# HGRN2 recurrence and gated short convolution as one parallel hybrid block

A Trainium2 kernel in Tile, and a series of changes to it. Each change is traced through the code, then its result is given.

The kernel computes the value projection in two loops of `v_mms`, then fourteen `pair` calls, each a seven-product Winograd scheme over float32r high and low parts (84 counted matmuls). `Stream` counts matmuls issued through `pe.mm`, and `pe.later` places side work (row norms, `scores`, `combine`, conv norms) between them. PE and SP keep program order under `tc.manual_schedule`, while ScalarE, VectorE and GpSimd work is placed by the scheduler, which also adds every semaphore. Weights pass through the six-slot pools `hip` and `lop`, row-norm transposes and weight differences through the two-slot `pst`, head and norm results through the two-slot `psb`, and pair products through four single-slot PSUM banks. The output loop adds the residual, takes row norms and stores the result.

## The reference

~~~python
import jax, jax.numpy as jnp
from jax import lax
import numpy as np
D_MODEL = 1024
BATCH = 1
SEQ = 1024
DEPTH = 1
CHUNK = 64
D_MIX = D_MODEL
D_HGRN = D_MIX // 2
D_CONV = D_MIX - D_HGRN
HGRN_HEAD_DIM = 128
HGRN_HEADS = D_HGRN // HGRN_HEAD_DIM
CONV_WIDTH = 3
CONV_GROUPS = 8
EPS = 1e-6
IN_COLS = 4 * D_HGRN + 4 * D_CONV
kernel_name = "hgrn2_shortconv_parallel_hybrid"
def rmsnorm(x, g):
    xf = x.astype(jnp.float32)
    y = xf * lax.rsqrt(jnp.mean(xf * xf, axis=-1, keepdims=True) + EPS)
    return (y * g.astype(jnp.float32)).astype(x.dtype)
def grouped_rmsnorm(x, g, n_groups):
    bsz, s, w = x.shape
    xf = x.astype(jnp.float32).reshape(bsz, s, n_groups, w // n_groups)
    y = xf * lax.rsqrt(jnp.mean(xf * xf, axis=-1, keepdims=True) + EPS)
    return (y.reshape(bsz, s, w) * g.astype(jnp.float32)).astype(x.dtype)
def hgrn2_chunkwise(q, log_f, k, v):
    bsz, s, h, dk = q.shape
    dv = v.shape[-1]
    nc = s // CHUNK
    def split(t):
        return t.reshape(bsz, nc, CHUNK, h, t.shape[-1]).transpose(0, 3, 1, 2, 4)
    q, log_f, k, v = (split(t).astype(jnp.float32) for t in (q, log_f, k, v))
    b = jnp.cumsum(log_f, axis=3)
    g = b[..., -1:, :]
    q_dec = q * jnp.exp(b)
    k_inv = k * jnp.exp(-b)
    k_end = k * jnp.exp(g - b)
    causal = jnp.tril(jnp.ones((CHUNK, CHUNK), dtype=bool))
    scores = jnp.einsum('bhnck,bhnsk->bhncs', q_dec, k_inv)
    scores = jnp.where(causal, scores, 0.0)
    o_intra = jnp.einsum('bhncs,bhnsv->bhncv', scores, v)
    chunk_update = jnp.einsum('bhnsk,bhnsv->bhnkv', k_end, v)
    chunk_decay = jnp.exp(g[..., 0, :])
    def step(state, inp):
        dec, upd = inp
        return dec[..., None] * state + upd, state
    s0 = jnp.zeros((bsz, h, dk, dv), jnp.float32)
    _, s_before = lax.scan(step, s0, (jnp.moveaxis(chunk_decay, 2, 0),
                                      jnp.moveaxis(chunk_update, 2, 0)))
    s_before = jnp.moveaxis(s_before, 0, 2)
    o_inter = jnp.einsum('bhnck,bhnkv->bhncv', q_dec, s_before)
    o = o_intra + o_inter
    return o.transpose(0, 2, 3, 1, 4).reshape(bsz, s, h, dv)
def causal_depthwise_conv(u, w):
    c = u.shape[-1]
    return lax.conv_general_dilated(
        u, w.astype(u.dtype)[:, None, :], window_strides=(1,),
        padding=[(CONV_WIDTH - 1, 0)],
        dimension_numbers=('NWC', 'WIO', 'NWC'), feature_group_count=c)
def setup_inputs(seed: int = 0) -> dict:
    key = jax.random.key(seed)
    ks = jax.random.split(key, 9)
    f32 = jnp.float32
    x = jax.random.normal(ks[0], (BATCH, SEQ, D_MODEL), f32)
    norm_gain = 1.0 + 0.02 * jax.random.normal(ks[1], (DEPTH, D_MODEL), f32)
    w_in = jax.random.normal(ks[2], (DEPTH, D_MODEL, IN_COLS), f32) * D_MODEL ** -0.5
    lb_logits = 1.0 + 0.1 * jax.random.normal(ks[3], (DEPTH + 1, D_HGRN), f32)
    conv_w = jax.random.normal(ks[4], (DEPTH, CONV_WIDTH, D_CONV), f32) * CONV_WIDTH ** -0.5
    hgrn_norm_gain = 1.0 + 0.02 * jax.random.normal(ks[5], (DEPTH, D_HGRN), f32)
    conv_norm_gain = 1.0 + 0.02 * jax.random.normal(ks[6], (DEPTH, D_CONV), f32)
    w_out = jax.random.normal(ks[7], (DEPTH, D_MIX, D_MODEL), f32) * D_MIX ** -0.5
    final_norm_gain = 1.0 + 0.02 * jax.random.normal(ks[8], (D_MODEL,), f32)
    return {"x": x, "norm_gain": norm_gain, "w_in": w_in, "lb_logits": lb_logits,
            "conv_w": conv_w, "hgrn_norm_gain": hgrn_norm_gain,
            "conv_norm_gain": conv_norm_gain, "w_out": w_out,
            "final_norm_gain": final_norm_gain}
def reference(x, norm_gain, w_in, lb_logits, conv_w, hgrn_norm_gain,
              conv_norm_gain, w_out, final_norm_gain):
    bsz, s, _ = x.shape
    lower_bounds = jnp.cumsum(jax.nn.softmax(lb_logits.astype(jnp.float32), axis=0), axis=0)
    splits = [D_HGRN, 2 * D_HGRN, 3 * D_HGRN, 4 * D_HGRN,
              4 * D_HGRN + D_CONV, 4 * D_HGRN + 2 * D_CONV, 4 * D_HGRN + 3 * D_CONV]
    for l in range(DEPTH):
        h = rmsnorm(x, norm_gain[l])
        proj = jnp.einsum('bsd,dc->bsc', h, w_in[l])
        q, f_logit, i_in, z_a, u, gate_b, gate_c, z_b = jnp.split(proj, splits, axis=-1)
        lb = lower_bounds[l]
        f = lb + (1.0 - lb) * jax.nn.sigmoid(f_logit.astype(jnp.float32))
        log_f = jnp.log(f)
        k = 1.0 - f
        hs = (bsz, s, HGRN_HEADS, HGRN_HEAD_DIM)
        o_a = hgrn2_chunkwise(q.reshape(hs), log_f.reshape(hs), k.reshape(hs), i_in.reshape(hs))
        o_a = grouped_rmsnorm(o_a.reshape(bsz, s, D_HGRN).astype(x.dtype),
                              hgrn_norm_gain[l], HGRN_HEADS)
        o_a = o_a * jax.nn.silu(z_a)
        y_b = gate_b * causal_depthwise_conv(gate_c * u, conv_w[l])
        o_b = grouped_rmsnorm(y_b, conv_norm_gain[l], CONV_GROUPS) * jax.nn.silu(z_b)
        mixed = jnp.concatenate([o_a, o_b], axis=-1)
        x = x + jnp.einsum('bsc,cd->bsd', mixed, w_out[l])
    return rmsnorm(x, final_norm_gain)
_drawn_inputs = setup_inputs
def setup_inputs(seed=0):
    import zlib
    import numpy as np
    out = dict(_drawn_inputs(seed))
    spreads = {}
    factors = {}
    for name, (base, spread) in spreads.items():
        noise = np.random.default_rng([zlib.crc32(name.encode()), seed]).standard_normal(out[name].shape)
        drawn = base * np.exp(spread * noise) if base else spread * noise
        out[name] = __import__('jax').numpy.asarray(drawn.astype(out[name].dtype))
    for name, factor in factors.items():
        out[name] = (out[name] * factor).astype(out[name].dtype)
    return out
~~~

## The kernel

This version passes the check below.

~~~python
import heapq
from contextlib import ExitStack
import concourse.bass as bass
import concourse.tile as tile
from concourse import mybir
from concourse.masks import make_identity
from concourse._compat import with_exitstack
F32 = mybir.dt.float32
F32R = mybir.dt.float32r
I32 = mybir.dt.int32
AF = mybir.ActivationFunctionType
ALU = mybir.AluOpType
PSUM = bass.MemoryType.PSUM
P = 128
D = 1024
S = 1024
NK = D // P
NT = S // P
W = 512
NH = 4
CH = 64
EPS = 1e-6
NWARM = 8
STEP = 18
NLAG = 36
AHEAD = 200
TLAG = 6
C_NG, C_HLB, C_CW, C_CG, C_HG = 0, 8, 16, 28, 32
NCOL = 36
A11, A12, A22, S1, S2, S3, S4 = range(7)
OPERAND = {"M1": (A11, "B11"), "M2": (A12, "B21"), "M3": (S4, "B22"), "M4": (A22, "T4"), "M5": (S1, "T1"),
           "M6": (S2, "T2"), "M7": (S3, "T3")}
ORDER = ["M1", "M5", "M2", "M6", "M3", "M4", "M7"]
ORDER0 = ["M1", "M2", "M5", "M4", "M6", "M3", "M7"]
class Stream:
    def __init__(self, nc):
        self.T, self.n, self.heap, self.seq = nc.tensor, 0, [], 0
    def mm(self, *args, **kw):
        self.T.matmul(*args, **kw)
        self.n += 1
        if self.heap and self.heap[0][0] <= self.n:
            heapq.heappop(self.heap)[2]()
    def later(self, delay, fn):
        heapq.heappush(self.heap, (self.n + delay, self.seq, fn))
        self.seq += 1
    def flush(self):
        while self.heap:
            heapq.heappop(self.heap)[2]()
@with_exitstack
def hybrid_block(ctx: ExitStack, tc: tile.TileContext, xT, x, wv, wpair, wout, cols, fgain, out):
    nc = tc.nc
    A, V, G, T = nc.scalar, nc.vector, nc.gpsimd, nc.tensor
    const = ctx.enter_context(tc.tile_pool(name="const", bufs=1))
    hip = ctx.enter_context(tc.tile_pool(name="hip", bufs=6))
    lop = ctx.enter_context(tc.tile_pool(name="lop", bufs=6))
    rawp = ctx.enter_context(tc.tile_pool(name="rawp", bufs=4))
    tmp = ctx.enter_context(tc.tile_pool(name="tmp", bufs=8))
    qk = ctx.enter_context(tc.tile_pool(name="qk", bufs=2))
    sm = ctx.enter_context(tc.tile_pool(name="sm", bufs=2))
    dram = ctx.enter_context(tc.tile_pool(name="dram", bufs=2, space=bass.MemoryType.DRAM))
    psa = ctx.enter_context(tc.tile_pool(name="psa", bufs=1, space=PSUM))
    psb = ctx.enter_context(tc.tile_pool(name="psb", bufs=2, space=PSUM))
    pst = ctx.enter_context(tc.tile_pool(name="pst", bufs=2, space=PSUM))
    ctx.enter_context(tc.manual_schedule(engines={mybir.EngineType.PE, mybir.EngineType.SP}))
    pe = Stream(nc)
    BUFS = {"tmp": 8, "keep": 4, "cn": 3}
    def t512(name, tag="tmp"):
        return tmp.tile([P, W], F32, tag=tag, name=name, bufs=BUFS[tag])
    def bank_a(i, name):
        return psa.tile([P, W], F32, tag=f"ps{i}", name=name)
    def f32(ap):
        return ap.bitcast(F32)
    XH = const.tile([P, 7, 4, W], F32R, name="XH")
    XL = const.tile([P, 7, 4, W], F32R, name="XL")
    rst = const.tile([P, NT], F32, name="rst")
    vo = const.tile([P, NT, W], F32, name="vo")
    mb = const.tile([P, 4, S], F32, name="mb")
    col = const.tile([P, NCOL], F32, name="col")
    epsc = const.tile([P, 1], F32, name="epsc")
    ones = const.tile([P, 1], F32, name="ones")
    zeros = const.tile([P, 1], F32, name="zeros")
    ident = const.tile([P, P], F32, name="ident")
    pa = [bank_a(t, f"pv{t}") for t in range(4)]
    V.memset(zeros, 0.0)
    V.memset(epsc, EPS)
    V.memset(ones, 1.0)
    for _ in range(NWARM):
        T.matmul(pa[3][:, :P], zeros.to_broadcast([P, P]), zeros.to_broadcast([P, P]), start=True, stop=True)
    make_identity(nc, ident)
    x0 = {}
    def x_at(hf, k):
        return x0[k] if hf == 0 else mb[:, k % 4, (k // 4) * W:(k // 4 + 1) * W]
    def v_parts(hf, k):
        b = ((S2, S1), (S3, S4))[hf][k // 4]
        return XH[:, b, k % 4, :], XL[:, b, k % 4, :]
    wvs = {}
    def split(hi, lo, src, eng=V):
        A.copy(hi, src)
        eng.tensor_tensor(lo, src, f32(hi), op=ALU.subtract)
    def load_wv(k):
        if k < 4:
            hi, lo = XH[:, A22, k, :], XL[:, A22, k, :]
        else:
            hi = hip.tile([P, W], F32R, tag="hi", name=f"wvh{k}")
            lo = lop.tile([P, W], F32R, tag="lo", name=f"wvl{k}")
        raw = rawp.tile([P, W], F32, tag="raw", name=f"wv{k}")
        nc.sync.dma_start(raw, wv[k])
        split(hi, lo, raw)
        wvs[k] = hi, lo
    V_ORDER = [range(NK), [4, 5, 6, 7, 0, 1, 2, 3]]
    def load_x(hf, k):
        if hf == 0:
            x0[k] = t512(f"x0_{k}")
        at = x_at(hf, k)
        hi, lo = v_parts(hf, k)
        g = col[:, C_NG + k:C_NG + k + 1]
        nc.sync.dma_start(at, xT[k, :, hf * W:(hf + 1) * W])
        if hf == 0 and k == 0:
            nc.sync.dma_start(col, cols)
        A.activation(hi, at, AF.Copy, scale=g)
        V.scalar_tensor_tensor(lo, at, g, f32(hi), op0=ALU.mult, op1=ALU.subtract)
    ssx = const.tile([P, 2, 4], F32, name="ssx")
    ssy = const.tile([P, 4], F32, name="ssy")
    def row_sum(t):
        xr = vo[:, 2 * t:2 * t + 2, :]
        nc.sync.dma_start(xr, x[t * P:(t + 1) * P, :].rearrange("p (a c) -> p a c", c=W))
        A.activation(xr, xr, AF.Square, accum_out=ssx[:, 0, t:t + 1])
    def half_row_sum(i):
        t, a = divmod(i, 2)
        xr = t512(f"xr{i}", "keep" if i < 4 else "cn") if i < 7 else qk.tile([P, W], F32, tag="kh", name="xr7")
        nc.sync.dma_start(xr, x[(4 + t) * P:(5 + t) * P, a * W:(a + 1) * W])
        A.activation(xr, xr, AF.Square, accum_out=(ssy if a else ssx[:, 1])[:, t:t + 1])
    def stats(hf):
        r = rst[:, 4 * hf:4 * hf + 4]
        with tc.high_priority(AHEAD):
            if hf == 1:
                V.tensor_tensor(ssx[:, 1], ssx[:, 1], ssy, op=ALU.add)
            A.activation(r, ssx[:, hf], AF.Sqrt, bias=epsc, scale=1.0 / D)
            V.reciprocal(r, r)
    def normalise(hf):
        pr = pst.tile([P, W], F32, tag="t", name=f"pr{hf}")
        for t in range(4):
            T.transpose(pr[:, t * P:(t + 1) * P], rst[:, 4 * hf + t:4 * hf + t + 1].to_broadcast([P, P]), ident)
        for k in (0, 4, 1, 5, 2, 6, 3, 7):
            at = x_at(hf, k)
            with tc.high_priority(AHEAD):
                V.scalar_tensor_tensor(at, at, col[:, C_NG + k:C_NG + k + 1], pr, op0=ALU.mult, op1=ALU.mult)
    def split_a(b, eng, ks=range(4)):
        for k in ks:
            at = x_at(*{A11: (0, k), A12: (0, k + 4), A22: (1, k + 4)}[b])
            split(XH[:, b, k, :], XL[:, b, k, :], at, eng)
    SUMS = {S3: ((0, 0), (0, 0), (1, 0), ALU.subtract), S1: ((1, 0), (1, 0), (1, 4), ALU.add),
            S2: ((1, 4), (1, 4), (0, 0), ALU.subtract), S4: ((0, 4), (0, 4), (1, 4), ALU.subtract)}
    def x_sum(which, k, eng):
        (h0, k0), (h1, k1), (h2, k2), op = SUMS[which]
        eng.tensor_tensor(x_at(h0, k + k0), x_at(h1, k + k1), x_at(h2, k + k2), op=op)
    def split_sum(which, k):
        h0, k0 = SUMS[which][0]
        split(XH[:, which, k, :], XL[:, which, k, :], x_at(h0, k + k0))
    def v_mms(hf, tiles, k):
        xh, xl = v_parts(hf, k)
        wh, wl = wvs[k]
        for t, p_ in enumerate(tiles):
            c = slice(t * P, (t + 1) * P)
            pe.mm(p_, xh[:, c], wh, start=(k == V_ORDER[hf][0]), stop=False)
            pe.mm(p_, xh[:, c], wl, start=False, stop=False)
            pe.mm(p_, xl[:, c], wh, start=False, stop=(k == V_ORDER[hf][-1]))
    def v_out(hf, tiles):
        for t, p_ in enumerate(tiles):
            with tc.high_priority(AHEAD):
                A.activation(vo[:, 4 * hf + t, :], p_, AF.Copy, scale=rst[:, 4 * hf + t:4 * hf + t + 1])
    pe.later(7 * 12 + 6, lambda: normalise(0))
    for k in range(NK):
        load_wv(k)
        load_x(0, k)
        if 2 <= k < 6:
            row_sum(k - 2)
        if k == NK - 1:
            stats(0)
        v_mms(0, pa, k)
    for i, k in enumerate(V_ORDER[1]):
        load_x(1, k)
        if 1 <= i < 5:
            half_row_sum(2 * i - 2)
            half_row_sum(2 * i - 1)
    stats(1)
    pe.later(46, lambda: normalise(1))
    pb = [psb.tile([P, W], F32, tag="ps", name=f"pv{t}") for t in range(4, 6)]
    mask = const.tile([P, P], F32, name="mask")
    G.memset(mask, 1.0)
    G.affine_select(out=mask, in_=mask, pattern=[[1, P]], compare_op=ALU.is_ge, fill=0.0, base=0,
                    channel_multiplier=-1)
    bones = const.tile([P, 2], F32, name="bones")
    G.memset(bones, 0.0)
    G.memset(bones[0:64, 0:1], 1.0 / 64)
    G.memset(bones[64:128, 1:2], 1.0 / 64)
    NS = 3
    scbuf = [const.tile([P, P], F32, name=f"sc{i}") for i in range(NS)]
    for s_ in scbuf:
        G.memset(s_, 0.0)
    lbt = const.tile([P, 4, NH], F32, name="lbt")
    l0, l1 = col[:, C_HLB:C_HLB + NH], col[:, C_HLB + NH:C_HLB + 2 * NH]
    V.tensor_tensor(lbt[:, 0], l0, l1, op=ALU.max)
    V.tensor_tensor(lbt[:, 1], l0, lbt[:, 0], op=ALU.subtract)
    V.tensor_tensor(lbt[:, 2], l1, lbt[:, 0], op=ALU.subtract)
    ex = const.tile([P, 2, NH], F32, name="ex")
    A.activation(ex, lbt[:, 1:3], AF.Exp)
    V.tensor_tensor(lbt[:, 3], ex[:, 0], ex[:, 1], op=ALU.add)
    V.reciprocal(lbt[:, 3], lbt[:, 3])
    lb = const.tile([P, NH], F32, name="lb")
    V.tensor_tensor(lb, ex[:, 0], lbt[:, 3], op=ALU.mult)
    oml = const.tile([P, NH], F32, name="oml")
    V.tensor_scalar(oml, lb, -1.0, 1.0, op0=ALU.mult, op1=ALU.add)
    noml = const.tile([P, NH], F32, name="noml")
    V.tensor_scalar(noml, oml, -1.0, None, op0=ALU.mult)
    npair = wpair.shape[0]
    wops = {}
    def prep(n):
        b = {}
        for name, i in (("b11", 0), ("b12", 1), ("b21", 3), ("b22", 2)):
            b[name] = rawp.tile([P, W], F32, tag="raw", name=f"{name}_{n}")
            nc.sync.dma_start(b[name], wpair[n, i])
        ops = {}
        def part(name, src):
            hi = hip.tile([P, W], F32R, tag="hi", name=f"h{name}_{n}")
            lo = lop.tile([P, W], F32R, tag="lo", name=f"l{name}_{n}")
            split(hi, lo, src)
            ops[name] = hi, lo
        def diff(name, a, b_):
            t = pst.tile([P, W], F32, tag="t", name=f"{name}_{n}")
            V.tensor_tensor(t, a, b_, op=ALU.subtract)
            return t
        t = {}
        def operand(name):
            if name not in t:
                t[name] = {
                    "T1": lambda: diff("t1", b["b12"], b["b11"]),
                    "T2": lambda: diff("t2", b["b22"], operand("T1")),
                    "T3": lambda: diff("t3", b["b22"], b["b12"]),
                    "T4": lambda: diff("t4", b["b21"], operand("T2")),
                }.get(name, lambda: b[name.lower()])()
            return t[name]
        for step in ORDER0 if n == 0 else ORDER:
            part(OPERAND[step][1], operand(OPERAND[step][1]))
        wops[n] = ops
    def product(ps, a, w, first):
        wh_, wl_ = w
        more = {} if first else {"skip_group_check": True}
        for k in range(4):
            c = slice(k * P, (k + 1) * P)
            pe.mm(ps, wh_[:, c], XH[:, a, k, :], start=(first and k == 0), stop=False, **more)
            pe.mm(ps, wh_[:, c], XL[:, a, k, :], start=False, stop=False, **more)
            pe.mm(ps, wl_[:, c], XH[:, a, k, :], start=False, stop=(k == 3), **more)
    free = [2, 0, 3, 1]
    def pair(n, c11, c12, c22, c21, mid=None):
        ops = wops.pop(n)
        ib, id_, ia, ie = free
        free[:] = [ia, id_, ie, ib]
        def keep(name, ps):
            t = t512(f"{name}_{n}", "keep")
            with tc.high_priority(AHEAD):
                A.copy(t, ps)
            return t
        banks = {key: bank_a(i, f"p{key}_{n}") for key, i in (("b", ib), ("d", id_), ("a", ia), ("e", ie))}
        kept = {}
        for i, step in enumerate(ORDER0 if n == 0 else ORDER):
            key, first, name = {"M1": ("b", True, "m1"), "M2": ("a", True, None), "M3": ("d", False, None),
                                "M4": ("e", True, "m4"), "M5": ("d", True, "m5"), "M6": ("b", False, "u2"),
                                "M7": ("b", False, None)}[step]
            ps = banks[key]
            product(ps, OPERAND[step][0], ops[OPERAND[step][1]], first)
            if name is not None:
                kept[name] = keep(name, ps)
            if step == "M2":
                c11(ps, kept["m1"])
            elif step == "M3":
                c12(ps, kept["u2"])
            elif step == "M7":
                c22(ps, kept["m5"])
                c21(ps, kept["m4"])
            if i == 2 and n + 1 < npair:
                prep(n + 1)
            if step == "M6" and mid is not None:
                mid()
    def add(out_, ps, t):
        V.tensor_tensor(out_, ps, t, op=ALU.add)
    def head(h, n):
        gates = [None, None]
        gts = sm.tile([P, NT, 2], F32, tag="gt", name=f"gt{h}")
        qhs = [qk.tile([P, W], F32, tag="qh", name=f"qh{h}_{hf}") for hf in range(2)]
        lbc, omc, nomc = lb[:, h:h + 1], oml[:, h:h + 1], noml[:, h:h + 1]
        def forget(hf):
            def on(ps, t):
                nm = f"{h}_{hf}"
                s_ = t512(f"f{nm}")
                add(s_, ps, t)
                A.activation(s_, s_, AF.Sigmoid)
                kh = qk.tile([P, W], F32, tag="kh", name=f"kh{nm}")
                A.activation(kh, s_, AF.Identity, scale=nomc, bias=omc)
                A.activation(s_, s_, AF.Identity, scale=omc, bias=lbc)
                e = t512(f"e{nm}")
                for c0 in range(0, W, CH):
                    V.tensor_tensor_scan(e[:, c0:c0 + CH], s_[:, c0:c0 + CH], zeros.to_broadcast([P, CH]), 1.0, op0=ALU.mult,
                                         op1=ALU.add)
                ei = t512(f"ei{nm}")
                for c0 in range(0, W, W // 4):
                    V.reciprocal(ei[:, c0:c0 + W // 4], e[:, c0:c0 + W // 4])
                ev = e.rearrange("p (a b c) -> p a b c", b=2, c=CH)
                eiv = ei.rearrange("p (a b c) -> p a b c", b=2, c=CH)
                gt = gts[:, 4 * hf:4 * hf + 4]
                A.copy(gt, ev[:, :, :, CH - 1])
                G.tensor_tensor(kh, kh, ei, op=ALU.mult)
                khv = kh.rearrange("p (a b c) -> p a b c", b=2, c=CH)
                G.tensor_tensor(khv[:, :, 0, :], khv[:, :, 0, :], gt[:, :, 0:1].to_broadcast([P, 4, CH]), op=ALU.mult)
                G.tensor_tensor(ev[:, :, 0, :], ev[:, :, 0, :], eiv[:, :, 0, CH - 1:CH].to_broadcast([P, 4, CH]),
                                op=ALU.mult)
                gates[hf] = kh, e
            return on
        def query(hf):
            def on(ps, t):
                add(qhs[hf], ps, t)
            return on
        pair(n, forget(0), query(0), query(1), forget(1))
        for hf in range(2):
            V.tensor_tensor(qhs[hf], qhs[hf], gates[hf][1], op=ALU.mult)
        gg = sm.tile([P, NT - 1], F32, tag="gg", name=f"gg{h}")
        V.tensor_tensor(gg, gts[:, 0:NT - 1, 1], gts[:, 1:NT, 0], op=ALU.mult)
        kts, states, decayed = {}, {}, {}
        def scores(pr):
            hf, a = divmod(pr, 4)
            n_ = f"{h}_{pr}"
            kp, qp = gates[hf][0][:, a * P:(a + 1) * P], qhs[hf][:, a * P:(a + 1) * P]
            psc = psb.tile([P, 2, P], F32, tag="ps", name=f"psc{n_}")
            T.matmul(psc[:, 0], kp, qp, start=True, stop=True)
            T.transpose(psc[:, 1], kp, ident)
            kts[pr] = sm.tile([P, P], F32, tag="kt", name=f"kt{n_}", bufs=3)
            with tc.high_priority(AHEAD):
                A.copy(kts[pr], psc[:, 1])
                V.copy_predicated(scbuf[(h * NT + pr) % NS], mask.bitcast(I32), psc[:, 0])
        def combine(pr):
            hf, a = divmod(pr, 4)
            n_ = f"{h}_{pr}"
            qp = qhs[hf][:, a * P:(a + 1) * P]
            vp = vo[:, pr, h * P:(h + 1) * P]
            sc, state = scbuf[(h * NT + pr) % NS], states.get(pr)
            po = psb.tile([P, 2, P], F32, tag="ps", name=f"po{n_}")
            if pr < NT - 1:
                T.matmul(po[:, 1], kts[pr], vp, start=True, stop=True)
            if state is not None:
                T.matmul(po[:, 0], qp, state, start=True, stop=False)
            T.matmul(po[:, 0], sc, vp, start=(state is None), stop=True)
            if pr < NT - 1:
                st = sm.tile([P, P], F32, tag="state", name=f"st{n_}")
                g = gg[:, pr:pr + 1]
                with tc.high_priority(AHEAD):
                    if state is None:
                        V.tensor_scalar(st, po[:, 1], g, None, op0=ALU.mult)
                    else:
                        V.scalar_tensor_tensor(st, po[:, 1], g, decayed[pr], op0=ALU.mult, op1=ALU.add)
                states[pr + 1] = st
                if pr < NT - 2:
                    decayed[pr + 1] = sm.tile([P, P], F32, tag="dec", name=f"dec{n_}")
                    A.activation(decayed[pr + 1], st, AF.Copy, scale=gg[:, pr + 1:pr + 2])
            A.copy(vp, po[:, 0])
            sq = sm.tile([P, P], F32, tag="sq", name=f"sq{n_}", bufs=1)
            A.activation(sq, po[:, 0], AF.Square, accum_out=ssa[:, h, pr:pr + 1])
            if pr < NT - 1:
                pe.later(STEP if pr else STEP + 8, lambda: combine(pr + 1))
                if pr < NT - 2:
                    pe.later(1, lambda: scores(pr + 2))
            else:
                head_norm(h)
        pe.later(26, lambda: scores(0))
        pe.later(34, lambda: scores(1))
        pe.later(52, lambda: combine(0))
    ssa = const.tile([P, NH, NT], F32, name="ssa")
    def head_norm(h):
        s = ssa[:, h, :]
        A.activation(s, s, AF.Sqrt, bias=epsc, scale=1.0 / P)
        V.reciprocal(s, s)
        for hf in range(2):
            ov = vo[:, 4 * hf:4 * hf + 4, h * P:(h + 1) * P]
            G.tensor_tensor(ov, ov, s[:, 4 * hf:4 * hf + 4].unsqueeze(2).to_broadcast([P, 4, P]), op=ALU.mult)
    def conv_y(j, hf):
        return mb[:, j, hf * W:(hf + 1) * W]
    def conv_in(j, n):
        cw = [col[:, C_CW + 3 * j + i:C_CW + 3 * j + i + 1] for i in range(3)]
        us = [t512(f"us{j}_{hf}") for hf in range(2)]
        def conv(hf):
            y, cu = conv_y(j, hf), us[hf]
            A.activation(y, cu, AF.Copy, scale=cw[2])
            for i in (1, 2):
                V.scalar_tensor_tensor(y[:, i:], cu[:, :W - i], cw[2 - i], y[:, i:], op0=ALU.mult, op1=ALU.add)
                if hf == 1:
                    V.scalar_tensor_tensor(y[:, :i], us[0][:, W - i:], cw[2 - i], y[:, :i], op0=ALU.mult, op1=ALU.add)
        c1 = t512(f"c{j}_1")
        def on_c0(ps, t):
            c0 = t512(f"c{j}_0")
            add(c0, ps, t)
            V.tensor_tensor(us[0], us[0], c0, op=ALU.mult)
            conv(0)
        def on_u1(ps, t):
            add(us[1], ps, t)
            V.tensor_tensor(us[1], us[1], c1, op=ALU.mult)
        pair(n, lambda ps, t: add(us[0], ps, t), on_c0, lambda ps, t: add(c1, ps, t), on_u1)
        conv(1)
    def conv_out(j, n):
        cg = col[:, C_CG + j:C_CG + j + 1]
        def norm(hf, sq):
            nm = f"{j}_{hf}"
            pss = psb.tile([P, 2, 4], F32, tag="ps", name=f"pss{nm}")
            for t in range(4):
                T.matmul(pss[:, :, t], sq[:, t * P:(t + 1) * P], bones, start=True, stop=True)
            r2 = sm.tile([P, 2, 4], F32, tag="r2", name=f"r2{nm}")
            A.activation(r2, pss, AF.Sqrt, bias=epsc, scale=1.0)
            V.reciprocal(r2, r2)
            def to_rows():
                prr = psb.tile([2 * 4, P], F32, tag="ps", name=f"prr{nm}")
                T.transpose(prr, r2.rearrange("p g t -> p (g t)"), ident)
                rr = sm.tile([2 * 4, P], F32, tag="rr", name=f"rr{nm}", bufs=1)
                A.copy(rr, prr)
                pe.later(8, lambda: store(rr))
            def store(rr):
                rows = dram.tile([2 * 4, P], F32, tag="rows", name=f"rows{nm}")
                nc.sync.dma_start(rows, rr)
                pe.later(16, lambda: load(rows))
            def load(rows):
                rs2 = t512(f"rs2{nm}", "cn")
                for g in range(2):
                    nc.sync.dma_start(rs2[g * 64:(g + 1) * 64, :],
                                      rows[g * 4:(g + 1) * 4].rearrange("t p -> (t p)").partition_broadcast(64))
                pe.later(16, lambda: scale(rs2))
            def scale(rs2):
                y = conv_y(j, hf)
                V.scalar_tensor_tensor(y, y, cg, rs2, op0=ALU.mult, op1=ALU.mult)
            pe.later(14, to_rows)
        def on_b(hf):
            def on(ps, t):
                nm = f"{j}_{hf}"
                y = conv_y(j, hf)
                b = t512(f"b{nm}", "cn")
                add(b, ps, t)
                V.tensor_tensor(y, y, b, op=ALU.mult)
                A.activation(b, y, AF.Square)
                pe.later(NLAG, lambda: norm(hf, b))
            return on
        def on_z(hf):
            def on(ps, t):
                nm = f"{j}_{hf}"
                y = conv_y(j, hf)
                z = t512(f"z{nm}")
                add(z, ps, t)
                sg = t512(f"sg{nm}")
                A.activation(sg, z, AF.Sigmoid)
                G.tensor_tensor(z, z, sg, op=ALU.mult)
                zs[hf] = z
                if hf == 0:
                    G.tensor_tensor(y, y, z, op=ALU.mult)
            return on
        zs = [None, None]
        def on_b1(ps, t):
            on_b(1)(ps, t)
            y = conv_y(j, 1)
            G.tensor_tensor(y, y, zs[1], op=ALU.mult)
        pair(n, on_b(0), on_z(0), on_z(1), on_b1)
    place = {4: (A11, 0), 5: (A11, 2), 6: (A12, 0), 7: (A12, 2), 0: (S2, 0), 1: (S2, 2), 2: (S1, 0), 3: (S1, 2)}
    def mixed(part, k, hf):
        b, u = place[k]
        return part[:, b, u + hf, :]
    def conv_split():
        for k in range(4, 8):
            for hf in range(2):
                hi = mixed(XH, k, hf)
                A.copy(hi, conv_y(k - 4, hf))
                V.tensor_tensor(mixed(XL, k, hf), conv_y(k - 4, hf), f32(hi), op=ALU.subtract)
    def gate_a(i, n, mid=None):
        todo = []
        def on(j, hf):
            def on_(ps, t):
                z = t512(f"za{j}_{hf}")
                sg = qk.tile([P, W], F32, tag="kh", name=f"sga{j}_{hf}")
                add(z, ps, t)
                A.activation(sg, z, AF.Sigmoid)
                G.tensor_tensor(z, z, sg, op=ALU.mult)
                def channels():
                    pt = psb.tile([P, W], F32, tag="ps", name=f"pt{j}_{hf}")
                    for t_ in range(4):
                        T.transpose(pt[:, t_ * P:(t_ + 1) * P], vo[:, 4 * hf + t_, j * P:(j + 1) * P], ident)
                    V.scalar_tensor_tensor(z, pt, col[:, C_HG + j:C_HG + j + 1], z, op0=ALU.mult, op1=ALU.mult)
                    todo.append((j, hf, z))
                pe.later(1, channels)
            return on_
        pair(n, on(2 * i, 0), on(2 * i + 1, 0), on(2 * i + 1, 1), on(2 * i, 1), mid)
        return todo
    def a_split(todo):
        for j, hf, z in todo:
            hi = mixed(XH, j, hf)
            A.copy(hi, z)
            V.tensor_tensor(mixed(XL, j, hf), z, f32(hi), op=ALU.subtract)
    v_out(0, pa)
    tiles = pb + [bank_a(0, "pv6"), bank_a(1, "pv7")]
    for i, k in enumerate(V_ORDER[1]):
        v_mms(1, tiles, k)
        if i == 0:
            split_a(A11, V)
        if i == 2:
            split_a(A12, G)
        if i == 3:
            prep(0)
            for k_ in range(4):
                x_sum(S3, k_, V)
                x_sum(S1, k_, V)
                split_sum(S1, k_)
        if i >= 4:
            split_a(A22, G, [k])
    v_out(1, tiles)
    for k in range(4):
        x_sum(S2, k, V)
        split_sum(S2, k)
        x_sum(S4, k, V)
        split_sum(S4, k)
    for k in range(4):
        split_sum(S3, k)
    wo = {}
    OUT_ORDER = [4, 5, 6, 7, 0, 1, 2, 3]
    def load_out(n, k):
        i = OUT_ORDER.index(k)
        if n == 1:
            hi, lo = [part[:, (S3, A22)[i // 4], i % 4, :] for part in (XH, XL)]
        elif i >= 5:
            hi, lo = [part[:, S4, i - 5, :] for part in (XH, XL)]
        else:
            hi = hip.tile([P, W], F32R, tag="hi", name=f"woh{k}")
            lo = lop.tile([P, W], F32R, tag="lo", name=f"wol{k}")
        raw = rawp.tile([P, W], F32, tag="raw", name=f"wo{n}_{k}")
        nc.sync.dma_start(raw, wout[n, k])
        split(hi, lo, raw)
        wo[n, k] = hi, lo
    for h in range(NH):
        head(h, 3 * h)
        conv_in(h, 3 * h + 1)
        conv_out(h, 3 * h + 2)
    first = gate_a(0, 12)
    def mid():
        conv_split()
        a_split(first)
        for k in OUT_ORDER[:5]:
            load_out(0, k)
    second = gate_a(1, 13, mid)
    for k in OUT_ORDER[5:]:
        load_out(0, k)
    ssr = const.tile([P, 2, NT], F32, name="ssr")
    rf = const.tile([P, NT], F32, name="rf")
    groups = [[0, 1]] + [[t] for t in range(2, NT)]
    jobs = [(0, g) for g in groups] + [(1, [t]) for t in range(NT)]
    xres, r0, r1 = {}, {}, {}
    ssl = const.tile([P, 1], F32, name="ssl")
    def out_mms(ps, slots, n, ks, c0=0, c1=W):
        for k in ks:
            hi, lo = wo[n, k]
            wh, wl = hi[:, c0:c1], lo[:, c0:c1]
            for p_, t in zip(ps, slots):
                p_ = p_[:, c0:c1]
                c = slice(t % 4 * P, (t % 4 + 1) * P)
                xh, xl = mixed(XH, k, t // 4)[:, c], mixed(XL, k, t // 4)[:, c]
                pe.mm(p_, xh, wh, start=(k == OUT_ORDER[0]), stop=False)
                pe.mm(p_, xh, wl, start=False, stop=False)
                pe.mm(p_, xl, wh, start=False, stop=(k == OUT_ORDER[-1]))
    def residual(i):
        if i < len(jobs):
            n, g = jobs[i]
            for t in g:
                xres[n, t] = t512(f"xo{n}_{t}")
                nc.sync.dma_start(xres[n, t], x[t * P:(t + 1) * P, n * W:(n + 1) * W])
    residual(0)
    residual(1)
    gf = [qk.tile([P, W], F32, tag="qh", name=f"gf{n}") for n in range(2)]
    for n in range(2):
        nc.sync.dma_start(gf[n], fgain[n * W:(n + 1) * W].partition_broadcast(P))
    for i, (n, g) in enumerate(jobs):
        last = i == len(jobs) - 1
        for c0, c1 in [(0, W // 2), (W // 2, W)] if last else [(0, W)]:
            ps = []
            for t in g:
                ps.append(bank_a(free[0], f"po{n}_{t}_{c0}"))
                free.append(free.pop(0))
            if i == 0:
                out_mms(ps, g, n, OUT_ORDER[:6])
                pe.flush()
                a_split(second)
                for k in range(NK):
                    load_out(1, OUT_ORDER[k])
                out_mms(ps, g, n, OUT_ORDER[6:])
            else:
                out_mms(ps, g, n, OUT_ORDER, c0, c1)
            for t, po in zip(g, ps):
                xr = xres[n, t]
                if c0 == 0:
                    if n == 0:
                        r0[t] = vo[:, t, :]
                    else:
                        r1[t] = t512(f"r1_{t}")
                r = (r0 if n == 0 else r1)[t][:, c0:c1]
                V.tensor_tensor(r, po[:, c0:c1], xr[:, c0:c1], op=ALU.add)
                A.activation(xr[:, c0:c1], r, AF.Square, accum_out=ssr[:, n, t:t + 1] if c0 == 0 else ssl)
                if n == 0:
                    G.tensor_tensor(r, r, gf[0], op=ALU.mult)
                elif last:
                    V.tensor_tensor(r, r, gf[1][:, c0:c1], op=ALU.mult)
        residual(i + 2)
        if n == 0:
            continue
        t = g[0]
        rc, ot = rf[:, t:t + 1], out[t * P:(t + 1) * P, :]
        y0, y1 = t512(f"y0_{t}", "keep"), t512(f"y1_{t}", "keep")
        V.tensor_tensor(rc, ssr[:, 0, t:t + 1], ssr[:, 1, t:t + 1], op=ALU.add)
        if last:
            V.tensor_scalar(rc, rc, 1.0 / D, EPS, op0=ALU.mult, op1=ALU.add)
            A.activation(rc, ssl, AF.Sqrt, bias=rc, scale=1.0 / D)
            V.reciprocal(rc, rc)
            V.tensor_scalar(y0, r0[t], rc, None, op0=ALU.mult)
            nc.sync.dma_start(ot[:, :W], y0)
            A.activation(y1[:, :W // 2], r1[t][:, :W // 2], AF.Copy, scale=rc)
            V.tensor_scalar(y1[:, W // 2:], r1[t][:, W // 2:], rc, None, op0=ALU.mult)
            nc.sync.dma_start(ot[:, W:], y1)
        else:
            A.activation(rc, rc, AF.Sqrt, bias=epsc, scale=1.0 / D)
            V.reciprocal(rc, rc)
            V.scalar_tensor_tensor(y1, r1[t], rc, gf[1], op0=ALU.mult, op1=ALU.mult)
            A.activation(y0, r0[t], AF.Copy, scale=rc)
            nc.sync.dma_start(ot[:, :W], y0)
            nc.sync.dma_start(ot[:, W:], y1)
    pe.flush()
_OUT_SHAPE = (1, S, D)
def _pack(inputs):
    import numpy as np
    x = np.asarray(inputs["x"])[0]
    w = np.asarray(inputs["w_in"])[0]
    wo = np.asarray(inputs["w_out"])[0]
    def blocks(c0, c1):
        def one(half, c):
            return w[half * W:(half + 1) * W, c:c + P].reshape(4, P, P).transpose(1, 0, 2).reshape(P, W)
        return np.stack([one(0, c0), one(0, c1), one(1, c1), one(1, c0)])
    pairs = []
    for h in range(NH):
        pairs.append((W + h * P, h * P))
        pairs.append((4 * W + h * P, 6 * W + h * P))
        pairs.append((5 * W + h * P, 7 * W + h * P))
    pairs += [(3 * W, 3 * W + P), (3 * W + 2 * P, 3 * W + 3 * P)]
    lb = np.asarray(inputs["lb_logits"]).reshape(2, NH, P).transpose(2, 0, 1).reshape(P, 2 * NH)
    cw = np.asarray(inputs["conv_w"])[0].reshape(3, 4, P).transpose(2, 1, 0).reshape(P, 12)
    ng = np.asarray(inputs["norm_gain"])[0].reshape(NK, P).T
    cg = np.asarray(inputs["conv_norm_gain"])[0].reshape(4, P).T
    hg = np.asarray(inputs["hgrn_norm_gain"])[0].reshape(4, P).T
    c = np.ascontiguousarray
    return {
        "xT": c(x.T.reshape(NK, P, S)),
        "x": c(x),
        "wv": c(w[:, 2 * W:3 * W].reshape(NK, P, W)),
        "wpair": c(np.stack([blocks(*p) for p in pairs])),
        "wout": c(np.stack([wo[:, :W].reshape(NK, P, W), wo[:, W:].reshape(NK, P, W)])),
        "cols": c(np.concatenate([ng, lb, cw, cg, hg], axis=1)),
        "fgain": c(np.asarray(inputs["final_norm_gain"])),
    }
def kernel(**inputs):
    import concourse.bacc as bacc
    from concourse.bass_utils import run_bass_kernel_spmd
    arrays = _pack(inputs)
    nc = bacc.Bacc("TRN2", target_bir_lowering=False, num_devices=1, dynamic_dma_scratch_size=256)
    args = [nc.dram_tensor(k, a.shape, mybir.dt.from_np(a.dtype), kind="ExternalInput").ap()
            for k, a in arrays.items()]
    out = nc.dram_tensor("out", (S, D), F32, kind="ExternalOutput").ap()
    with tile.TileContext(nc, schedule_with_timeline_sim=True) as tc:
        hybrid_block(tc, *args, out)
    r = run_bass_kernel_spmd(nc, [arrays], core_ids=[0])
    return r.results[0]["out"].reshape(_OUT_SHAPE)
~~~

## The check

Each version is built for the chip and then run in the instruction-level simulator with its race detector on. The run must end, and the outputs must be finite and agree with the reference within bounds. A version can fail by a data race (a PSUM bank conflict among them), a semaphore race, a deadlock, NaN or inf, wrong values, a read of memory that it has not written, or a refusal by the build. The simulator fills memory that was never written with NaN and refuses most reads of bytes that still belong to an earlier tile. Tile gives a tile its slot at its first write; tiles of one tag take their slots in the order in which the code first writes them, while other ready work may be reordered; a deadlock over slots is found when the kernel is built.

## Change 1, to the kernel above

~~~diff
--- before.py
+++ after.py
@@ -22,7 +22,7 @@
 EPS = 1e-6
 NWARM = 8
 STEP = 18
-NLAG = 36
+NLAG = 30
 AHEAD = 200
 TLAG = 6
 C_NG, C_HLB, C_CW, C_CG, C_HG = 0, 8, 16, 28, 32
@@ -184,7 +184,7 @@
             half_row_sum(2 * i - 2)
             half_row_sum(2 * i - 1)
     stats(1)
-    pe.later(46, lambda: normalise(1))
+    pe.later(24, lambda: normalise(1))
     pb = [psb.tile([P, W], F32, tag="ps", name=f"pv{t}") for t in range(4, 6)]
     mask = const.tile([P, P], F32, name="mask")
     G.memset(mask, 1.0)
@@ -370,9 +370,9 @@
                     pe.later(1, lambda: scores(pr + 2))
             else:
                 head_norm(h)
-        pe.later(26, lambda: scores(0))
-        pe.later(34, lambda: scores(1))
-        pe.later(52, lambda: combine(0))
+        pe.later(20, lambda: scores(0))
+        pe.later(30, lambda: scores(1))
+        pe.later(50, lambda: combine(0))
     ssa = const.tile([P, NH, NT], F32, name="ssa")
     def head_norm(h):
         s = ssa[:, h, :]
@@ -497,16 +497,17 @@
             hi = mixed(XH, j, hf)
             A.copy(hi, z)
             V.tensor_tensor(mixed(XL, j, hf), z, f32(hi), op=ALU.subtract)
+    p7 = bank_a(0, "pv7")
     v_out(0, pa)
-    tiles = pb + [bank_a(0, "pv6"), bank_a(1, "pv7")]
+    tiles = pb + [p7]
     for i, k in enumerate(V_ORDER[1]):
         v_mms(1, tiles, k)
         if i == 0:
+            prep(0)
             split_a(A11, V)
         if i == 2:
             split_a(A12, G)
         if i == 3:
-            prep(0)
             for k_ in range(4):
                 x_sum(S3, k_, V)
                 x_sum(S1, k_, V)
~~~

The change shortens NLAG and the delays of normalise(1), scores and combine, runs prep(0) after the first step of the second v_mms loop, and makes tiles pb plus one bank. Two things are to be checked: whether v_mms and v_out over tiles fill every row block of vo that combine reads, and whether prep(0) and normalise(1) get their hip, lop and pst slots without waiting on later PE work.

`tiles = pb + [p7]` holds three tiles, so `v_out(1, tiles)` writes `vo` blocks 4, 5 and 6. Block 7 keeps the squares of x left by `row_sum(3)`, and `combine(7)` would multiply by them. That fault of values needs a run to show; a deadlock over slots stops the build first.

With three tiles a `v_mms` call counts 9: n is 105, 114 and 123 after i = 0, 1, 2. `prep(0)` comes at 105 and `normalise(1)` at 96 + 24 = 120, so `pst` is first written in the order t1, t2, t4, t3, `pr1`.

Of six `hi` slots, B11, B21, T1 and T4 hold four until pair 0, beside `wvh6` and `wvh7`. T2 therefore needs `wvh6`, whose last readers are matmuls 121 and 123. Until T2 is split, t2 keeps one `pst` slot; t3 keeps the other, because T3's `hi` tile comes after T2's. `pr1` needs one of those slots. PE, in program order, stands at its transposes in front of matmul 121, and the circle is closed.

Verdict: it deadlocks.

Result: the version deadlocked.

~~~text
DeadlockException: Deadlock detected!
Tile hT2_0_437 (needed by I-439, InstTensorCopy from kernel.py::98) is waiting for a slot of tag 'hi' of pool 'hip' (bufs=6); all of that tag's slots are held by hB11_0_415, hB21_0_419, hT1_0_425, hT4_0_433, wvh6_253, wvh7_275.
Tile pr1_474 (needed by I-475, InstMatmult from kernel.py::143) is waiting for a slot of tag 't' of pool 'pst' (bufs=2); all of that tag's slots are held by t2_0_429, t3_0_445.
Tile b22_1_679 (needed by I-680, InstDMACopy from kernel.py::222) is waiting for a slot of tag 'raw' of pool 'rawp' (bufs=4); all of that tag's slots are held by b11_1_673, b12_1_675, b21_1_677, b22_0_413.
If the tiles on a line above must be live at the same time, raise bufs= for their tag or give some of them another tag.
[cut]
~~~

## Change 2, to the kernel above

~~~diff
--- before.py
+++ after.py
@@ -22,7 +22,7 @@
 EPS = 1e-6
 NWARM = 8
 STEP = 18
-NLAG = 36
+NLAG = 40
 AHEAD = 200
 TLAG = 6
 C_NG, C_HLB, C_CW, C_CG, C_HG = 0, 8, 16, 28, 32
~~~

The change raises NLAG from 36 to 40, so each norm call in conv_out is issued four counted matmuls later. Two things are to be checked: whether the chain norm, to_rows, store, load, scale is issued for every conv_y half before conv_split reads it, and whether the psb and cn slots taken in the new order are released without waiting on later PE or SP work.

The two `v_mms` loops count 192 matmuls and each pair 84, so pair 11, the last `conv_out`, ends at n = 1200. There `on_b1` queues its chain: `norm` at 1240, `to_rows` at 1254, `store` at 1262, `load` at 1278, `scale` at 1294. `channels` falls at 1237, 1261, 1285 and 1286, so none meets a count of the chain. `mid`, which calls `conv_split`, runs after the fourth product of pair 13, at 1284 + 48 = 1332. Every other half is scaled before 1294.

Counted from the end of a head's pair, `combine(5)` issues at 150, `scores(7)` at 151, the first `norm` at 160, `combine(6)` at 168, `to_rows` at 174, `combine(7)` at 186, the second `norm` at 208. Each opens a `psb` tile; the readers that release the tile two before it are ScalarE and VectorE instructions fed by matmuls already issued. In `cn` the two `b` tiles span 120 to 160 and 168 to 208, the two `rs2` tiles 198 to 214 and 246 to 262. At most two of three slots are live, so SP never waits there for later work.

Verdict: it passes the check.

Result: the version passed the check.

## Change 3, to the kernel above

~~~diff
--- before.py
+++ after.py
@@ -22,7 +22,7 @@
 EPS = 1e-6
 NWARM = 8
 STEP = 18
-NLAG = 36
+NLAG = 30
 AHEAD = 200
 TLAG = 6
 C_NG, C_HLB, C_CW, C_CG, C_HG = 0, 8, 16, 28, 32
@@ -184,7 +184,7 @@
             half_row_sum(2 * i - 2)
             half_row_sum(2 * i - 1)
     stats(1)
-    pe.later(46, lambda: normalise(1))
+    pe.later(24, lambda: normalise(1))
     pb = [psb.tile([P, W], F32, tag="ps", name=f"pv{t}") for t in range(4, 6)]
     mask = const.tile([P, P], F32, name="mask")
     G.memset(mask, 1.0)
@@ -370,9 +370,9 @@
                     pe.later(1, lambda: scores(pr + 2))
             else:
                 head_norm(h)
-        pe.later(26, lambda: scores(0))
-        pe.later(34, lambda: scores(1))
-        pe.later(52, lambda: combine(0))
+        pe.later(20, lambda: scores(0))
+        pe.later(30, lambda: scores(1))
+        pe.later(50, lambda: combine(0))
     ssa = const.tile([P, NH, NT], F32, name="ssa")
     def head_norm(h):
         s = ssa[:, h, :]
@@ -407,33 +407,20 @@
     def conv_out(j, n):
         cg = col[:, C_CG + j:C_CG + j + 1]
         def norm(hf, sq):
-            nm = f"{j}_{hf}"
-            pss = psb.tile([P, 2, 4], F32, tag="ps", name=f"pss{nm}")
+            pss = psb.tile([P, 2, 4], F32, tag="ps", name=f"pss{j}_{hf}")
             for t in range(4):
                 T.matmul(pss[:, :, t], sq[:, t * P:(t + 1) * P], bones, start=True, stop=True)
-            r2 = sm.tile([P, 2, 4], F32, tag="r2", name=f"r2{nm}")
+            r2 = sm.tile([P, 2, 4], F32, tag="r2", name=f"r2{j}_{hf}")
             A.activation(r2, pss, AF.Sqrt, bias=epsc, scale=1.0)
             V.reciprocal(r2, r2)
-            def to_rows():
-                prr = psb.tile([2 * 4, P], F32, tag="ps", name=f"prr{nm}")
-                T.transpose(prr, r2.rearrange("p g t -> p (g t)"), ident)
-                rr = sm.tile([2 * 4, P], F32, tag="rr", name=f"rr{nm}", bufs=1)
-                A.copy(rr, prr)
-                pe.later(8, lambda: store(rr))
-            def store(rr):
-                rows = dram.tile([2 * 4, P], F32, tag="rows", name=f"rows{nm}")
-                nc.sync.dma_start(rows, rr)
-                pe.later(16, lambda: load(rows))
-            def load(rows):
-                rs2 = t512(f"rs2{nm}", "cn")
-                for g in range(2):
-                    nc.sync.dma_start(rs2[g * 64:(g + 1) * 64, :],
-                                      rows[g * 4:(g + 1) * 4].rearrange("t p -> (t p)").partition_broadcast(64))
-                pe.later(16, lambda: scale(rs2))
-            def scale(rs2):
-                y = conv_y(j, hf)
-                V.scalar_tensor_tensor(y, y, cg, rs2, op0=ALU.mult, op1=ALU.mult)
-            pe.later(14, to_rows)
+            rows = dram.tile([2, 4, P], F32, tag="rows", name=f"rows{j}_{hf}")
+            nc.sync.dma_start(rows.rearrange("g t p -> p (g t)"), r2.rearrange("p g t -> p (g t)"))
+            rs2 = t512(f"rs2{j}_{hf}", "cn")
+            for g in range(2):
+                nc.sync.dma_start(rs2[g * 64:(g + 1) * 64, :],
+                                  rows[g].rearrange("t p -> (t p)").partition_broadcast(64))
+            y = conv_y(j, hf)
+            V.scalar_tensor_tensor(y, y, cg, rs2, op0=ALU.mult, op1=ALU.mult)
         def on_b(hf):
             def on(ps, t):
                 nm = f"{j}_{hf}"
@@ -504,9 +491,9 @@
         if i == 0:
             split_a(A11, V)
         if i == 2:
+            prep(0)
             split_a(A12, G)
         if i == 3:
-            prep(0)
             for k_ in range(4):
                 x_sum(S3, k_, V)
                 x_sum(S1, k_, V)
~~~

The change shortens several delays, moves prep(0) one step earlier, and makes norm store r2 to rows through a transposed DRAM pattern, reload it and scale at once. Two things are to be checked: whether rows holds each group's values in token order before the rs2 loads read it, and whether the cn slots and in-order SP queue never wait on work issued behind them.

`pss[:, :, t]` has tokens on partitions, so `r2[p, g, t]` belongs to token 128t + p. The destination `rows.rearrange("g t p -> p (g t)")` puts that value at rows[g, t, p], and `rows[g].rearrange("t p -> (t p)")` reads 512 values in token order. The Trainium skill, "DMA: Bandwidth & Descriptors", lets only a completion wait order two DMAs; the scheduler tracks the write of `rows` and makes both loads wait for it.

Counted from the start of the conv_out pair, `b` is written at 36, `norm` runs at 66, the second `b` comes at 84, its `norm` at 114. `cn` receives b, rs2, b, rs2: three fit, and the fourth can take the first `b`'s slot, last read by the `pss` matmuls of 66. The SP store waits for `r2`, thus for matmuls already issued. The `prep` loads ahead of it wait for raw slots freed through products already issued.

`normalise(1)` at 96 + 24 = 120 precedes `prep(0)` at 132, so `pr1` takes its `pst` slot before t1. The last scaling is issued at 1230, before `conv_split` at 1332.

Verdict: it passes the check.

Result: the version passed the check.

## Change 4, on top of change 2

~~~diff
--- before.py
+++ after.py
@@ -22,7 +22,7 @@
 EPS = 1e-6
 NWARM = 8
 STEP = 18
-NLAG = 40
+NLAG = 30
 AHEAD = 200
 TLAG = 6
 C_NG, C_HLB, C_CW, C_CG, C_HG = 0, 8, 16, 28, 32
@@ -184,7 +184,7 @@
             half_row_sum(2 * i - 2)
             half_row_sum(2 * i - 1)
     stats(1)
-    pe.later(46, lambda: normalise(1))
+    pe.later(24, lambda: normalise(1))
     pb = [psb.tile([P, W], F32, tag="ps", name=f"pv{t}") for t in range(4, 6)]
     mask = const.tile([P, P], F32, name="mask")
     G.memset(mask, 1.0)
@@ -370,9 +370,9 @@
                     pe.later(1, lambda: scores(pr + 2))
             else:
                 head_norm(h)
-        pe.later(26, lambda: scores(0))
-        pe.later(34, lambda: scores(1))
-        pe.later(52, lambda: combine(0))
+        pe.later(20, lambda: scores(0))
+        pe.later(30, lambda: scores(1))
+        pe.later(50, lambda: combine(0))
     ssa = const.tile([P, NH, NT], F32, name="ssa")
     def head_norm(h):
         s = ssa[:, h, :]
@@ -504,9 +504,9 @@
         if i == 0:
             split_a(A11, V)
         if i == 2:
+            prep(0)
             split_a(A12, G)
         if i == 3:
-            prep(0)
             for k_ in range(4):
                 x_sum(S3, k_, V)
                 x_sum(S1, k_, V)
~~~

The change lowers NLAG to 30, shortens the delays of normalise(1), scores and combine, and calls prep(0) one step earlier in the second v_mms loop. Two things are to be checked: whether normalise(1) and prep(0) obtain their pst, hip and lop slots without waiting on later PE work, and whether scores and combine, issued earlier, find their operands written and psb slots that can be released.

With four tiles a `v_mms` call counts 12, so n is 108, 120, 132 and 144 after i = 0 to 3. `normalise(1)` is due at 96 + 24 = 120, on the last matmul of i = 1; `prep(0)` follows at 132. `pst` is first written in the order pr0, pr1, t1, t2, t4, t3, so the transposes of `pr1` find the second slot. Of six `hi` slots, B11 and B21 take the two spare ones, T1, T4 and T2 those of `wvh4` to `wvh6`, last read by 132, B22 that of `wvh7`, read by 144, and T3 that of B11, read by M1. `lop` follows the same order. Only M7 needs T3, so no wait looks forward.

`head` writes `qhs` and `gg` before its `pe.later` calls, so `scores` at 20 and `combine` at 50 wait only for other engines. `psb` tiles open at 148 (`combine(5)`), 149 (`scores(7)`), 150 (`norm`), 164 (`to_rows`), 166 and 184. Each needs the tile two before it, released by ScalarE and VectorE reads. The `kt` of `scores(7)` takes the slot that `combine(4)` read at 130.

Verdict: it passes the check.

Result: the version passed the check.

## Change 5, on top of change 4

~~~diff
--- before.py
+++ after.py
@@ -22,7 +22,7 @@
 EPS = 1e-6
 NWARM = 8
 STEP = 18
-NLAG = 30
+NLAG = 36
 AHEAD = 200
 TLAG = 6
 C_NG, C_HLB, C_CW, C_CG, C_HG = 0, 8, 16, 28, 32
@@ -184,7 +184,7 @@
             half_row_sum(2 * i - 2)
             half_row_sum(2 * i - 1)
     stats(1)
-    pe.later(24, lambda: normalise(1))
+    pe.later(46, lambda: normalise(1))
     pb = [psb.tile([P, W], F32, tag="ps", name=f"pv{t}") for t in range(4, 6)]
     mask = const.tile([P, P], F32, name="mask")
     G.memset(mask, 1.0)
@@ -251,7 +251,7 @@
             pe.mm(ps, wh_[:, c], XH[:, a, k, :], start=(first and k == 0), stop=False, **more)
             pe.mm(ps, wh_[:, c], XL[:, a, k, :], start=False, stop=False, **more)
             pe.mm(ps, wl_[:, c], XH[:, a, k, :], start=False, stop=(k == 3), **more)
-    free = [2, 0, 3, 1]
+    free = [1, 2, 3, 0]
     def pair(n, c11, c12, c22, c21, mid=None):
         ops = wops.pop(n)
         ib, id_, ia, ie = free
@@ -504,9 +504,9 @@
         if i == 0:
             split_a(A11, V)
         if i == 2:
-            prep(0)
             split_a(A12, G)
         if i == 3:
+            prep(0)
             for k_ in range(4):
                 x_sum(S3, k_, V)
                 x_sum(S1, k_, V)
~~~

The change restores NLAG, the normalise(1) delay and the place of prep(0), keeps the shorter scores and combine delays, and starts free at [1, 2, 3, 0]. Two things are to be checked: whether the first pair's M1, now in the bank of pv7, can start without a wait cycle through v_out and prep(0), and whether every later bank in the rotation is evacuated before its reuse.

`free = [1, 2, 3, 0]` gives pair 0 ib = 1, id_ = 2, ia = 3, ie = 0. M1 writes bank 1, which `pv7` fills up to matmul 192. The activation of `v_out(1, tiles)` that reads `pv7` needs those matmuls and `rst`, all issued ahead, and no `hi` tile. `normalise(1)` is issued at 142 and `prep(0)` at 144, after the last read of `wvh7`, so six of the seven `hi` tiles fit. Only T3 waits for M1, through B11's slot, and M7 is the last product. M1 waits for the copy of `pv7`; that copy waits for nothing behind M1.

M2 and M5 take banks 3 and 2, emptied by `v_out(0, pa)`, and M4 bank 0, emptied with `pv6`. `free[:] = [ia, id_, ie, ib]` then puts pair 1's M1, M5, M2 and M4 in banks 3, 2, 0 and 1. Their last readers, `c11`, `c12`, the copy to `m4`, and `c22` with `c21`, are ScalarE and VectorE work issued in pair 0. Each bank has one slot, so the next product waits for them; the same permutation serves all fourteen pairs.

Verdict: it passes the check.

Result: the version passed the check.

## Change 6, on top of change 3

~~~diff
--- before.py
+++ after.py
@@ -22,7 +22,7 @@
 EPS = 1e-6
 NWARM = 8
 STEP = 18
-NLAG = 30
+NLAG = 36
 AHEAD = 200
 TLAG = 6
 C_NG, C_HLB, C_CW, C_CG, C_HG = 0, 8, 16, 28, 32
@@ -184,7 +184,7 @@
             half_row_sum(2 * i - 2)
             half_row_sum(2 * i - 1)
     stats(1)
-    pe.later(24, lambda: normalise(1))
+    pe.later(46, lambda: normalise(1))
     pb = [psb.tile([P, W], F32, tag="ps", name=f"pv{t}") for t in range(4, 6)]
     mask = const.tile([P, P], F32, name="mask")
     G.memset(mask, 1.0)
@@ -370,9 +370,9 @@
                     pe.later(1, lambda: scores(pr + 2))
             else:
                 head_norm(h)
-        pe.later(20, lambda: scores(0))
-        pe.later(30, lambda: scores(1))
-        pe.later(50, lambda: combine(0))
+        pe.later(26, lambda: scores(0))
+        pe.later(34, lambda: scores(1))
+        pe.later(52, lambda: combine(0))
     ssa = const.tile([P, NH, NT], F32, name="ssa")
     def head_norm(h):
         s = ssa[:, h, :]
@@ -484,16 +484,17 @@
             hi = mixed(XH, j, hf)
             A.copy(hi, z)
             V.tensor_tensor(mixed(XL, j, hf), z, f32(hi), op=ALU.subtract)
+    p7 = bank_a(0, "pv7")
     v_out(0, pa)
-    tiles = pb + [bank_a(0, "pv6"), bank_a(1, "pv7")]
+    tiles = pb + [p7]
     for i, k in enumerate(V_ORDER[1]):
         v_mms(1, tiles, k)
         if i == 0:
             split_a(A11, V)
         if i == 2:
-            prep(0)
             split_a(A12, G)
         if i == 3:
+            prep(0)
             for k_ in range(4):
                 x_sum(S3, k_, V)
                 x_sum(S1, k_, V)
~~~

The change restores the earlier delays and the place of prep(0), keeps the inline norm, and makes tiles pb plus one bank allocated before v_out(0, pa). Two things are to be checked: whether v_mms and v_out over tiles fill every row block of vo that combine reads, and whether normalise(1), delayed by 46 counted matmuls, is issued before x_sum reads the second half of x.

`tiles = pb + [p7]` holds three tiles, so `v_out(1, tiles)` writes `vo[:, 4 * hf + t, :]` for blocks 4, 5 and 6 only. Block 7 was last written by `row_sum(3)`, whose `xr` is `vo[:, 6:8, :]` and whose Square is done in place. The bytes are written and finite, so nothing stops the read. In all four heads `combine(7)` takes `vp` from block 7 and multiplies the scores of tokens 896 to 1023 by squares of x instead of the projected values.

Three tiles make 9 counted matmuls per step: n is 132 after i = 3 and 141 after i = 4. `x_sum` for S3 and S1 is issued at 132, while `normalise(1)` is due at 96 + 46 = 142. The sums of the second half are taken from raw x, and S1 is split raw. This second fault also reaches the output comparison. With standard normal x and gains near 1 it shifts values by a few percent, while block 7 holds unrelated numbers, so the largest error lies in the last 128 tokens.

Verdict: it gives wrong values.

Result: the version gave wrong values.

~~~text
output 0 (1, 1024, 1024): relative error 1.828e-01 (under 2e-2 is asked for); farthest at (0, 960, 343): 1.7299364805221558 for -0.7919028997421265
~~~
